# A change to a kernel

A Trainium2 kernel in Tile for eight cores. Each change is traced through the code before it is run; then its result is given, and at the end why.

## The inputs

From the reference program:

~~~python
D_MODEL = 1024
BATCH = 1
SEQ = 256
DEPTH = 2
MIX_A = 512
SGU_GROUPS = 4
SGU_DG = MIX_A // SGU_GROUPS
CHUNK = 128
N_Q_HEADS = 8
N_KV_HEADS = 2
HEAD_DIM = 64
GQ = N_Q_HEADS // N_KV_HEADS
MIX_B = N_Q_HEADS * HEAD_DIM
MIX_WIDTH = MIX_A + MIX_B
WINDOW = 128
BLOCK = 128
N_BUCKETS = 32
MAX_DISTANCE = 128
D_FF = 2816
IN_COLS = 2 * MIX_A + MIX_B + 2 * N_KV_HEADS * HEAD_DIM
EPS = 1e-6
NEG_INF = -1e30
kernel_name = "hybrid_sgu_swa_macaron_encoder"
_drawn_inputs = setup_float32
def setup_float32(seed: int = 0) -> dict:
    key = jax.random.key(0)
    ks = jax.random.split(key, 20)
    f = jnp.float32
    nrm = lambda k, shape, scale: jax.random.normal(k, shape, f) * scale
    gain = lambda k, shape: 1.0 + 0.05 * jax.random.normal(k, shape, f)
    return {
        "x": jax.random.normal(ks[0], (BATCH, SEQ, D_MODEL), f),
        "ffn1_norm": gain(ks[1], (DEPTH, D_MODEL)),
        "ffn1_w_in": nrm(ks[2], (DEPTH, D_MODEL, 2 * D_FF), D_MODEL ** -0.5),
        "ffn1_w_out": nrm(ks[3], (DEPTH, D_FF, D_MODEL), D_FF ** -0.5),
        "mix_norm": gain(ks[4], (DEPTH, D_MODEL)),
        "w_mix_in": nrm(ks[5], (DEPTH, D_MODEL, IN_COLS), D_MODEL ** -0.5),
        "sgu_norm": gain(ks[6], (DEPTH, MIX_A)),
        "sgu_w": nrm(ks[7], (DEPTH, SGU_GROUPS, CHUNK, CHUNK), 0.5 * CHUNK ** -0.5),
        "sgu_b": gain(ks[8], (DEPTH, SGU_GROUPS, CHUNK)),
        "q_norm": gain(ks[9], (DEPTH, HEAD_DIM)),
        "k_norm": gain(ks[10], (DEPTH, HEAD_DIM)),
        "sink": nrm(ks[11], (DEPTH, N_Q_HEADS), 0.5),
        "rel_bias": nrm(ks[12], (N_BUCKETS, N_Q_HEADS), 0.5),
        "w_mix_out": nrm(ks[13], (DEPTH, MIX_WIDTH, D_MODEL), MIX_WIDTH ** -0.5),
        "ffn2_norm": gain(ks[14], (DEPTH, D_MODEL)),
        "ffn2_w_in": nrm(ks[15], (DEPTH, D_MODEL, 2 * D_FF), D_MODEL ** -0.5),
        "ffn2_w_out": nrm(ks[16], (DEPTH, D_FF, D_MODEL), D_FF ** -0.5),
    }
def setup_float32(seed=0):
    import zlib
    import numpy as np
    out = dict(_drawn_inputs(seed))
    spreads = {}
    factors = {'sgu_norm': 3.929, 'q_norm': 8.0, 'k_norm': 8.0, 'sink': 8.0}
    for name, (base, spread) in spreads.items():
        noise = np.random.default_rng([zlib.crc32(name.encode()), seed]).standard_normal(out[name].shape)
        drawn = base * np.exp(spread * noise) if base else spread * noise
        out[name] = __import__('jax').numpy.asarray(drawn.astype(out[name].dtype))
    for name, factor in factors.items():
        out[name] = (out[name] * factor).astype(out[name].dtype)
    return out
def setup_inputs():
    return {k: jnp.asarray(v).astype(jnp.bfloat16) for k, v in setup_float32(0).items()}
~~~

## The kernel

This version passes the check below. Lines that stand in the diff are not repeated here, as marked.

~~~python
import math
import ml_dtypes
import numpy as np
from concourse import mybir
import concourse.bass as bass
BF = mybir.dt.bfloat16
HF = mybir.dt.float16
F32 = mybir.dt.float32
A = mybir.AluOpType
AF = mybir.ActivationFunctionType
AX = mybir.AxisListType
ET = mybir.EngineType
G8 = [list(range(8))]
ALL = ("core_a", "core_b", "hbm")
D = 1024
EPS = 1e-6
GC = math.sqrt(2.0 / math.pi)
def input_shard_spec():
    return {
        "ffn1_w_out": (None, ALL, None),
        "ffn2_w_out": (None, ALL, None),
        "mix_norm": (None, ALL),
        "ffn2_norm": (None, ALL),
        "sgu_norm": (None, ALL),
        "sgu_w": (None, ("core_a", "core_b"), None, None),
        "sgu_b": (None, ("core_a", "core_b"), None),
        "sink": (None, ALL),
        "rel_bias": (None, ALL),
    }
def _bucket(rel):
    nb, max_dist = 16, 128
    ret = (rel > 0).astype(np.int32) * nb
    n = np.abs(rel)
    me = nb // 2
    large = me + (np.log(np.maximum(n, 1).astype(np.float32) / me) / math.log(max_dist / me) * (nb - me)).astype(np.int32)
# ... lines 36 to 53 stand in the diff
    PE, V, S, P = nc.tensor, nc.vector, nc.scalar, nc.gpsimd
# ... lines 55 to 61 stand in the diff
        tc.sbuf_pool(name="sb", bufs=2) as sb,
# ... lines 63 to 77 stand in the diff
        gcol = wp.tile([128, 15], F32, name="gcol")
        wg, wu, wo = {}, {}, {}
        for l in range(2):
            for f in (1, 2):
                wg[f, l] = wp.tile([128, 8, 352], BF, name=f"wg{f}{l}")
                wu[f, l] = wp.tile([128, 8, 352], BF, name=f"wu{f}{l}")
# ... lines 84 to 166 stand in the diff
                    s = cc.sems[sem_i[0]]
                    sem_i[0] += 1
                    inc = cc.remote_dma_broadcast_einops(dst[:], src[:], remote_sem=s, rearrange="R p S f -> S p R f")
                    cc.wait_inc(s, inc, acquire=[dst[:]])
                def ag(dst, src, pat="R p f -> S p R f"):
                    s = cc.sems[sem_i[0]]
                    sem_i[0] += 1
                    inc = cc.remote_dma_broadcast_einops(dst[:], src[:], remote_sem=s, repeat=pat)
                    cc.wait_inc(s, inc, acquire=[dst[:]])
                xin, rows, invc = [None, None], [None, None], [None, None]
                xold, xg = [None, None], [None, None]
                xin0 = [wp.tile([128, 8, 128], HF, name=f"xin0{h}") for h in range(2)]
# ... lines 179 to 224 stand in the diff
                    pu = ps.tile([128, 2, 128], F32, name="pu", tag="u")
                    pu2 = ps.tile([128, 128], F32, name="pu2", tag="u2")
                    def mm(o, w, c):
                        for r in range(8):
                            PE.matmul(o, w[:, r, c[0] : c[1]], xi[:, r, :], start=(r == 0), stop=(r == 7))
                    mm(pg[:, 0, :], g_w, cols[0])
                    iv = invc[h] if rows[h] is None else stat_col(h, True)
                    mm(pg[:, 1, :], g_w, cols[1])
# ... lines 233 to 264 stand in the diff
                    o1 = ps.tile([128, 4, 128], F32, name="o1", tag="o1")
                    for k in range(3):
                        if last:
                            PE.matmul(o0[:].rearrange("p a b -> p (a b)"), hh[:, k, :], w[:, k, 0:512], start=(k == 0), stop=(k == 2))
                            PE.matmul(o1[:].rearrange("p a b -> p (a b)"), hh[:, k, :], w[:, k, 512:1024], start=(k == 0), stop=(k == 2))
                        else:
# ... lines 271 to 467 stand in the diff
                flush(1)
~~~

## The check

Each version is built for the chip and then run in the instruction-level simulator with its race detector on. The run must end, and the outputs must be finite and agree with the reference within bounds. A version can fail by a data race, a semaphore race, a deadlock, NaN or inf, wrong values, a read of memory that it has not written, or a refusal by the build. The simulator fills memory that was never written with NaN and refuses most reads of bytes that still belong to an earlier tile. Tile gives a tile its slot at its first write; tiles of one tag take their slots in the order in which the code first writes them, while other ready work may be reordered; a deadlock over slots is found when the kernel is built. The race detector takes semaphore waits and drains, with what follows from them, as order. Queue order serves between TensorE's matmuls and transposes, except in the row-tile case below; on another engine it does not order a compute instruction's write after an earlier compute instruction's read, whatever the distance. It also counts as data races, when nothing orders them, two engines on one PSUM bank and 32-partition quadrant, reads included; two matmuls from different row tiles of one tiling mode into one bank and quadrant; and two Pool instructions in which different Q7 cores both read or both write the same 16 partitions, the cores being counted from each operand's start partition. A wait on an engine's compute instruction covers its earlier compute instructions. Most reads of SBUF or PSUM bytes last written under another tensor's name are refused, padding included.

## Change 1, to the kernel above

~~~diff
--- before.py
+++ after.py
@@ -36,18 +36,12 @@
     large = np.minimum(large, nb - 1)
     return ret + np.where(n < me, n, large).astype(np.int32)
 def _consts():
-    c = np.zeros((128, 128 + 128 + 512 + 128), np.float32)
-    c[:, 0:128] = np.eye(128)
-    c[:, 128:256] = np.eye(128) * 0.25
+    c = np.zeros((33, 512), np.float32)
     t = np.arange(512) - 255
     b = _bucket(t)
     ok = np.abs(t) <= 128
     for i in range(512):
-        if ok[i]:
-            c[b[i], 256 + i] = 1.0
-        else:
-            c[32, 256 + i] = 1.0
-    c[:, 768:896] = 1.0
+        c[b[i] if ok[i] else 32, i] = 1.0
     return c.astype(ml_dtypes.bfloat16)
 def kernel(tc, ins, outs):
     nc = tc.nc
@@ -55,7 +49,6 @@
     x, out = ins["x"], outs[0]
     const_d = nc.inline_tensor(_consts(), name="k_consts")
     vskew = nc.dram_tensor("vskew", [128, 512], BF, kind="Internal")
-    NF = 5 * 4 * 2 + 10
     with (
         tc.sbuf_pool(name="wp", bufs=1) as wp,
         tc.sbuf_pool(name="rp", bufs=1) as rp,
@@ -63,15 +56,19 @@
         tc.psum_pool(name="ps", bufs=1) as ps,
     ):
         pid = nc.sync.partition_id()
-        ppid = nc.gpsimd.partition_id()
         NSTAGE = 6
         ra = [[rp.tile([128, 8, 128], HF, name=f"ra{s}{h}") for h in range(2)] for s in range(NSTAGE)]
         rg = [[rp.tile([128, 8, 128], HF if s < 5 else BF, name=f"rg{s}{h}") for h in range(2)] for s in range(NSTAGE)]
         rs = [[rp.tile([8, 128], BF, name=f"rs{s}{h}") for h in range(2)] for s in range(NSTAGE - 1)]
         shared = [t[:] for grp in (ra, rg, rs) for pr in grp for t in pr]
-        cst = wp.tile([128, 896], BF, name="cst")
-        ident, ident4 = cst[:, 0:128], cst[:, 128:256]
-        ones = cst[:, 768:896]
+        cst = wp.tile([33, 512], BF, name="cst")
+        ident = wp.tile([128, 128], BF, name="ident")
+        identh = wp.tile([128, 128], HF, name="identh")
+        idhalf = wp.tile([128, 128], HF, name="idhalf")
+        identf = wp.tile([128, 128], F32, name="identf")
+        ones = wp.tile([128, 1], BF, name="ones")
+        mhalf = wp.tile([128, 2], F32, name="mhalf")
+        tiny = wp.tile([128, 4], F32, name="tiny")
         xa = [wp.tile([128, 1024], BF, name=f"xa{h}") for h in range(2)]
         xo = [wp.tile([128, 128], BF, name=f"xo{h}") for h in range(2)]
         grow = wp.tile([15, 128], BF, name="grow")
@@ -84,83 +81,83 @@
                 wo[f, l] = wp.tile([128, 3, 1024], BF, name=f"wo{f}{l}")
         wm = [wp.tile([128, 8, 384], BF, name=f"wm{l}") for l in range(2)]
         wmo = [wp.tile([128, 1024], BF, name=f"wmo{l}") for l in range(2)]
-        wsn = [wp.tile([128, 128], BF, name=f"wsn{l}") for l in range(2)]
+        wsn = wp.tile([128, 2, 128], BF, name="wsn")
         wsT = [wp.tile([128, 128], BF, name=f"wsT{l}") for l in range(2)]
-        gq = [wp.tile([128, 64], BF, name=f"gq{l}") for l in range(2)]
-        gk = [wp.tile([128, 64], BF, name=f"gk{l}") for l in range(2)]
-        gs = [wp.tile([128, 64], BF, name=f"gs{l}") for l in range(2)]
+        gq = wp.tile([128, 2, 64], BF, name="gq")
+        gk = wp.tile([128, 2, 64], BF, name="gk")
+        gs = wp.tile([128, 2, 64], BF, name="gs")
+        gqk = wp.tile([128, 2, 64], F32, name="gqk")
         snk = wp.tile([128, 2], BF, name="snk")
+        nsnk = wp.tile([128, 2], F32, name="nsnk")
         relc = wp.tile([33, 1], BF, name="relc")
         bias = [wp.tile([128, 256], BF, name=f"bias{h}") for h in range(2)]
         vb16 = wp.tile([128, 512], BF, name="vb16")
         Stile = [[wp.tile([128, 257], F32, name=f"S{l}{h}") for h in range(2)] for l in range(2)]
-        def ld_gate(f, l):
+        wq = []
+        def dep(a, b):
+            tc.add_manual_dep(a.ins, b.ins.name, mybir.DependencyInfo(mybir.DependencyClass.Sync, mybir.DependencyReason.DATA), reason="pace")
+        def release(n, inst=None):
+            for _ in range(n):
+                if wq:
+                    i = wq.pop(0)()
+                    if inst is not None:
+                        dep(i, inst)
+        def ld_in(f, l):
             w = ins[f"ffn{f}_w_in"][l, :, :]
-            return [
-                nc.sync.dma_start(out=wg[f, l][:, 4 * c : 4 * c + 4, :], in_=w[512 * c : 512 * c + 512, bass.ds(pid * 352, 352)].rearrange("(r p) c -> p r c", p=128))
-                for c in range(2)
-            ]
-        def ld_up(f, l):
-            w = ins[f"ffn{f}_w_in"][l, :, :]
-            return [
-                nc.sync.dma_start(out=wu[f, l][:, 4 * c : 4 * c + 4, :], in_=w[512 * c : 512 * c + 512, bass.ds(pid * 352 + 2816, 352)].rearrange("(r p) c -> p r c", p=128))
-                for c in range(2)
-            ]
+            def one(t, o, c):
+                return lambda: nc.sync.dma_start(out=t[f, l][:, 4 * c : 4 * c + 4, :], in_=w[512 * c : 512 * c + 512, bass.ds(pid * 352 + o, 352)].rearrange("(r p) c -> p r c", p=128))
+            wq.extend([one(wg, 0, 0), one(wg, 0, 1), one(wu, 2816, 0), one(wu, 2816, 1)])
         def ld_out(f, l):
             w = ins[f"ffn{f}_w_out"][l, :, :]
-            return [
-                nc.sync.dma_start(out=wo[f, l][:, 0:2, :], in_=w[0:256, :].rearrange("(a p) d -> p a d", p=128)),
-                nc.sync.dma_start(out=wo[f, l][32:128, 2, :], in_=w[256:352, :]),
-            ]
+            wq.append(lambda: nc.sync.dma_start(out=wo[f, l][:, 0, :], in_=w[0:128, :]))
+            wq.append(lambda: nc.sync.dma_start(out=wo[f, l][:, 1, :], in_=w[128:256, :]))
+            wq.append(lambda: nc.sync.dma_start(out=wo[f, l][32:128, 2, :], in_=w[256:352, :]))
         def ld_mix(l):
             w = ins["w_mix_in"][l, :, :]
             offs = [1024 + 64 * pid, 1536 + 64 * (pid // 4), 1664 + 64 * (pid // 4), 64 * pid, 512 + 64 * pid, 576 + 64 * pid - 128 * (pid % 2)]
-            r = [
-                nc.sync.dma_start(out=wm[l][:, :, 64 * i : 64 * i + 64], in_=w[:, bass.ds(o, 64)].rearrange("(r p) c -> p r c", p=128))
-                for i, o in enumerate(offs)
-            ]
+            def one(i, o):
+                return lambda: nc.sync.dma_start(out=wm[l][:, :, 64 * i : 64 * i + 64], in_=w[:, bass.ds(o, 64)].rearrange("(r p) c -> p r c", p=128))
+            wq.extend(one(i, o) for i, o in enumerate(offs))
             v = ins["w_mix_out"][l, :, :]
-            r.append(nc.sync.dma_start(out=wmo[l][0:64, :], in_=v[bass.ds(64 * pid, 64), :]))
-            r.append(nc.sync.dma_start(out=wmo[l][64:128, :], in_=v[bass.ds(64 * pid + 512, 64), :]))
-            return r
+            wq.append(lambda: nc.sync.dma_start(out=wmo[l][0:64, :], in_=v[bass.ds(64 * pid, 64), :]))
+            wq.append(lambda: nc.sync.dma_start(out=wmo[l][64:128, :], in_=v[bass.ds(64 * pid + 512, 64), :]))
         with tc.manual_schedule(engines={ET.PE, ET.DVE, ET.Activation, ET.Pool, ET.SP}):
+            V.memset(tiny[:], 0.0)
+            S.activation(tiny[:, 1:2], tiny[:, 0:1], AF.Silu)
+            ld_in(1, 0)
+            ld_out(1, 0)
+            ld_mix(0)
+            for f, l in ((2, 0), (1, 1)):
+                ld_in(f, l)
+                ld_out(f, l)
+            ld_mix(1)
+            ld_in(2, 1)
+            ld_out(2, 1)
             nc.sync.dma_start(out=xa[0][:], in_=x[0, 0:128, :])
-            nc.scalar.dma_start(out=cst[:], in_=const_d[:, :])
-            nc.scalar.dma_start(out=grow[0:8, :], in_=ins["ffn1_norm"][0, :].rearrange("(s p) -> s p", p=128))
-            ld_gate(1, 0)
+            S.dma_start(out=grow[0:8, :], in_=ins["ffn1_norm"][0, :].rearrange("(s p) -> s p", p=128))
+            S.dma_start(out=cst[:], in_=const_d[:, :])
+            S.dma_start(out=relc[0:32, :], in_=ins["rel_bias"][:, :])
+            release(2)
             nc.sync.dma_start(out=xa[1][:], in_=x[0, 128:256, :])
-            ld_up(1, 0)
+            release(2)
             for h in range(2):
                 nc.sync.dma_start(out=xo[h][:], in_=x[0, 128 * h : 128 * h + 128, bass.ds(pid * 128, 128)])
-            ld_out(1, 0)
+            nc.sync.dma_start(out=grow[8:9, :], in_=ins["ffn1_norm"][1:2, bass.ds(pid * 128, 128)])
+            S.dma_start(out=grow[9:11, :], in_=ins["mix_norm"][:, :])
+            S.dma_start(out=grow[11:13, :], in_=ins["ffn2_norm"][:, :])
+            S.dma_start(out=grow[13:15, :], in_=ins["sgu_b"][:, 0, :])
+            release(3)
+            V.memset(ones[:], 1.0)
+            V.memset(mhalf[:], -0.5)
             for f in (1, 2):
                 for l in range(2):
-                    P.memset(wo[f, l][0:32, 2, :], 0.0)
-            P.dma_start(out=grow[8:9, :], in_=ins["mix_norm"][0:1, :])
-            P.dma_start(out=grow[9:10, :], in_=ins["ffn2_norm"][0:1, :])
-            P.dma_start(out=grow[10:11, :], in_=ins["ffn1_norm"][1:2, bass.ds(ppid * 128, 128)])
-            P.dma_start(out=grow[11:12, :], in_=ins["mix_norm"][1:2, :])
-            P.dma_start(out=grow[12:13, :], in_=ins["ffn2_norm"][1:2, :])
-            P.dma_start(out=grow[13:15, :], in_=ins["sgu_b"][:, 0, :])
-            ld_mix(0)
-            P.memset(relc[32:33, :], -1.0e30)
-            P.dma_start(out=relc[0:32, :], in_=ins["rel_bias"][:, :])
-            P.dma_start(out=snk[:], in_=ins["sink"].rearrange("l o -> o l").partition_broadcast(128).rearrange("p o l -> p (o l)"))
-            for l in range(2):
-                P.dma_start(out=gq[l][:], in_=ins["q_norm"][l : l + 1, :].partition_broadcast(128).rearrange("p o l -> p (o l)"))
-                P.dma_start(out=gk[l][:], in_=ins["k_norm"][l : l + 1, :].partition_broadcast(128).rearrange("p o l -> p (o l)"))
-                P.dma_start(out=gs[l][:], in_=ins["sgu_norm"][l : l + 1, :].partition_broadcast(128).rearrange("p o l -> p (o l)"))
-                nc.sync.dma_start(out=wsn[l][:], in_=ins["sgu_w"][l, 0, :, :])
-            ld_gate(2, 0)
-            ld_up(2, 0)
-            ld_out(2, 0)
-            ld_gate(1, 1)
-            ld_up(1, 1)
-            ld_out(1, 1)
-            ld_mix(1)
-            ld_gate(2, 1)
-            ld_up(2, 1)
-            ld_out(2, 1)
+                    V.memset(wo[f, l][0:32, 2, :], 0.0)
+            V.memset(relc[32:33, :], -1.0e30)
+            P.memset(identf[:], 0.0)
+            P.affine_select(out=identf[:], in_=identf[:], compare_op=A.not_equal, fill=1.0, base=0, pattern=[[-1, 128]], channel_multiplier=1)
+            V.tensor_copy(ident[:], identf[:])
+            V.tensor_copy(identh[:], identf[:])
+            V.tensor_scalar(out=idhalf[:], in0=identf[:], scalar1=0.5, scalar2=None, op0=A.mult)
             with tc.collective(replica_groups=G8, shared_outs=shared, sems=len(shared)) as cc:
                 sem_i = [0]
                 def a2a(dst, src):
@@ -179,46 +176,44 @@
                 def init_half(h):
                     pt = ps.tile([128, 8, 128], BF, name=f"pt{h}", tag=("o0", "o1")[h])
                     for r in range(8):
-                        PE.transpose(pt[:, r, :], xa[h][:, 128 * r : 128 * r + 128], ident)
+                        PE.transpose(pt[:, r, :], xa[h][:, 128 * r : 128 * r + 128], ident[:])
                     sq = sb.tile([128, 1024], BF, name="sq0", tag="sq0")
                     ss = sb.tile([128, 1], F32, name="ss0", tag=f"ss0{h}")
                     S.activation(sq[:], xa[h][:], AF.Square, accum_out=ss[:])
                     if h == 0:
                         pgc = ps.tile([128, 8], BF, name="pgc", tag="st")
-                        PE.transpose(pgc[:], grow[0:8, :], cst[0:8, 0:8])
+                        PE.transpose(pgc[:], grow[0:8, :], ident[0:8, 0:8])
                         V.tensor_copy(gcol[:, 0:8], pgc[:])
-                    V.tensor_tensor(out=xin0[h][:], in0=pt[:], in1=gcol[:, 0:8].unsqueeze(2).to_broadcast([128, 8, 128]), op=A.mult)
+                    for c in range(2):
+                        V.tensor_tensor(out=xin0[h][:, 4 * c : 4 * c + 4, :], in0=pt[:, 4 * c : 4 * c + 4, :], in1=gcol[:, 4 * c : 4 * c + 4].unsqueeze(2).to_broadcast([128, 4, 128]), op=A.mult)
                     var = sb.tile([128, 1], F32, name="var0", tag=f"var{h}")
                     V.tensor_scalar(out=var[:], in0=ss[:], scalar1=1.0 / D, scalar2=EPS, op0=A.mult, op1=A.add)
                     iv = sb.tile([128, 1], HF, name="iv0", tag=f"iv{h}")
-                    P.tensor_tensor(out=iv[:], in0=var[:], in1=mhalf[:], op=A.pow)
+                    P.tensor_tensor(out=iv[:], in0=var[:], in1=mhalf[:, 0:1], op=A.pow)
                     invc[h] = iv
                     xin[h] = xin0[h]
                 def init_old(h):
                     px = ps.tile([128, 128], BF, name="px", tag="red")
-                    PE.transpose(px[:], xo[h][:], ident)
+                    PE.transpose(px[:], xo[h][:], ident[:])
                     xold[h] = sb.tile([128, 128], F32, name=f"xold{h}", tag=f"xold{h}")
                     V.tensor_copy(xold[h][:], px[:])
                     xg[h] = sb.tile([128, 128], F32, name=f"xg{h}", tag=f"xg{h}")
-                    V.tensor_scalar(out=xg[h][:], in0=px[:], scalar1=gcol[:, 8:9], scalar2=None, op0=A.mult)
-                mhalf = wp.tile([128, 4], F32, name="mhalf")
-                V.memset(mhalf[:], -0.5)
-                mhalf1 = mhalf
-                mhalf = mhalf[:, 0:1]
-                pend = [None, None]
+                    V.tensor_scalar(out=xg[h][:], in0=px[:], scalar1=gcol[:, 9:10], scalar2=None, op0=A.mult)
+                pend = [[], []]
+                NEXT = {9: 11, 11: 8, 8: 10, 10: 12}
                 def stat_col(h, bf):
                     pst = ps.tile([128, 1], F32, name="pst", tag="st")
-                    PE.matmul(pst[:], rows[h][:], ones[0:8, 0:1], start=True, stop=True)
+                    PE.matmul(pst[:], rows[h][:], ones[0:8, :], start=True, stop=True)
                     var = sb.tile([128, 1], F32, name="var", tag=f"var{h}")
                     V.tensor_scalar(out=var[:], in0=pst[:], scalar1=1.0 / D, scalar2=EPS, op0=A.mult, op1=A.add)
                     iv = sb.tile([128, 1], HF if bf else F32, name="iv", tag=f"iv{h}{bf}")
-                    P.tensor_tensor(out=iv[:], in0=var[:], in1=mhalf, op=A.pow)
+                    P.tensor_tensor(out=iv[:], in0=var[:], in1=mhalf[:, 0:1], op=A.pow)
                     return iv
-                def flush(h):
-                    if pend[h] is not None:
-                        f, pend[h] = pend[h], None
-                        f()
-                def ffn_in(h, f, l, hook):
+                def flush(h, n=9):
+                    for _ in range(n):
+                        if pend[h]:
+                            pend[h].pop(0)()
+                def ffn_in(h, f, l):
                     xi, g_w, u_w = xin[h], wg[f, l], wu[f, l]
                     cols = [(0, 128), (128, 256), (224, 352)]
                     pg = ps.tile([128, 3, 128], F32, name="pg", tag="g")
@@ -233,32 +228,28 @@
                     mm(pg[:, 2, :], g_w, cols[2])
                     mm(pu[:, 0, :], u_w, cols[0])
                     pbc = ps.tile([128, 128], F32, name="pbc", tag="st")
-                    PE.matmul(pbc[:], iv[:].to_broadcast([128, 128]), ident, start=True, stop=True)
+                    PE.matmul(pbc[:], iv[:].to_broadcast([128, 128]), identh[:], start=True, stop=True)
                     ibc = sb.tile([128, 128], HF, name="ibc", tag=f"ibc{h}")
                     S.activation(ibc[:], pbc[:], AF.Copy)
                     mm(pu[:, 1, :], u_w, cols[1])
-                    if hook:
-                        hook()
                     mm(pu2[:], u_w, cols[2])
                     gg = sb.tile([128, 3, 128], HF, name="gg", tag="gg")
                     V.tensor_tensor(out=gg[:], in0=pg[:], in1=ibc[:].unsqueeze(1).to_broadcast([128, 3, 128]), op=A.mult)
-                    th = sb.tile([128, 3, 128], HF, name="th", tag="th")
-                    S.activation(th[:], gg[:], AF.Tanh, scale=0.5)
+                    sl = sb.tile([128, 3, 128], HF, name="sl", tag="sl")
+                    S.activation(sl[:], gg[:], AF.Silu)
                     uu = sb.tile([128, 3, 128], HF, name="uu", tag="uu")
                     V.tensor_tensor(out=uu[:, 0:2, :], in0=pu[:], in1=ibc[:].unsqueeze(1).to_broadcast([128, 2, 128]), op=A.mult)
-                    aa = sb.tile([128, 3, 128], HF, name="aa", tag="aa")
-                    V.scalar_tensor_tensor(out=aa[:], in0=th[:], scalar=1.0, in1=gg[:], op0=A.add, op1=A.mult)
+                    V.tensor_tensor(out=uu[:, 2, :], in0=pu2[:], in1=ibc[:], op=A.mult)
                     hh = sb.tile([128, 3, 128], HF, name="hh", tag="hh")
-                    V.tensor_tensor(out=hh[:, 0:2, :], in0=aa[:, 0:2, :], in1=uu[:, 0:2, :], op=A.mult)
-                    V.tensor_tensor(out=uu[:, 2, :], in0=pu2[:], in1=ibc[:], op=A.mult)
-                    V.tensor_tensor(out=hh[:, 2, :], in0=aa[:, 2, :], in1=uu[:, 2, :], op=A.mult)
+                    V.tensor_tensor(out=hh[:], in0=sl[:], in1=uu[:], op=A.mult)
                     return hh
-                def evac_send(h, st, o0, o1):
+                def evac_send(h, st, o0, o1, n1):
                     po = sb.tile([128, 8, 128], HF, name="po", tag=f"po{h}")
-                    S.activation(po[:, 0:4, :], o0[:], AF.Copy)
-                    V.tensor_copy(po[:, 4:8, :], o1[:])
+                    V.tensor_copy(po[:, 0:4, :], o0[:])
+                    ev = S.activation(po[:, 4:8, :], o1[:], AF.Copy)
                     a2a(ra[st][h], po)
-                def ffn_out(h, f, l, st, last):
+                    release(n1, ev)
+                def ffn_out(h, f, l, st, last, mid=None):
                     hh = hhs[h]
                     w = wo[f, l]
                     o0 = ps.tile([128, 4, 128], F32, name="o0", tag="o0")
@@ -271,197 +262,221 @@
                             for d in range(8):
                                 o = (o0, o1)[d // 4]
                                 PE.matmul(o[:, d % 4, :], w[:, k, 128 * d : 128 * d + 128], hh[:, k, :], start=(k == 0 and d % 4 == 0), stop=(k == 2 and d % 4 == 3))
-                    evac_send(h, st, o0, o1)
+                        if k == 1 and mid:
+                            mid()
+                    evac_send(h, st, o0, o1, 2)
                 def reduce_to_next(h, st, idn, gi):
-                    def run():
+                    box = []
+                    def part1():
                         red = ps.tile([128, 128], F32, name="red", tag="red")
                         for s in range(8):
-                            PE.matmul(red[:], idn, ra[st][h][:, s, :], start=(s == 0), stop=(s == 7))
+                            PE.matmul(red[:], idn[:], ra[st][h][:, s, :], start=(s == 0), stop=(s == 7))
                         xs = sb.tile([128, 128], HF, name="xs", tag=f"xs{h}")
-                        V.scalar_tensor_tensor(out=xs[:], in0=red[:], scalar=gcol[:, gi : gi + 1], in1=xg[h][:], op0=A.mult, op1=A.add)
+                        ev = V.scalar_tensor_tensor(out=xs[:], in0=red[:], scalar=gcol[:, gi : gi + 1], in1=xg[h][:], op0=A.mult, op1=A.add)
                         ag(rg[st][h], xs)
+                        release(1, ev)
                         xn = sb.tile([128, 128], F32, name="xn", tag=f"xold{h}")
                         V.tensor_tensor(out=xn[:], in0=red[:], in1=xold[h][:], op=A.add)
                         sq = sb.tile([128, 128], BF, name="sq", tag=f"sq{h}")
                         S.activation(sq[:], xn[:], AF.Square)
+                        box.append((xn, sq))
+                    def part2():
+                        xn, sq = box[0]
                         prow = ps.tile([1, 128], F32, name="prow", tag="st")
-                        PE.matmul(prow[:], ones[:, 0:1], sq[:], start=True, stop=True)
+                        PE.matmul(prow[:], ones[:], sq[:], start=True, stop=True)
                         row = sb.tile([1, 128], BF, name="row", tag=f"row{h}")
                         S.activation(row[:], prow[:], AF.Copy)
                         ag(rs[st][h], row, "R p f -> S (R p) f")
                         xold[h] = xn
-                        if gi < 12:
+                        if gi != 12:
+                            ng = NEXT[gi]
                             xg[h] = sb.tile([128, 128], F32, name="xgn", tag=f"xg{h}")
-                            V.tensor_scalar(out=xg[h][:], in0=xn[:], scalar1=gcol[:, gi + 1 : gi + 2], scalar2=None, op0=A.mult)
+                            S.activation(xg[h][:], xn[:], AF.Copy, scale=gcol[:, ng : ng + 1])
                         else:
                             pxt = ps.tile([128, 128], F32, name="pxt", tag="red")
                             PE.transpose(pxt[:], xn[:], identf[:])
                             xg[h] = sb.tile([128, 128], F32, name="xT", tag=f"xg{h}")
                             V.tensor_copy(xg[h][:], pxt[:])
                         xin[h], rows[h] = rg[st][h], rs[st][h]
-                    return run
+                    return [part1, part2]
                 def reduce_final(h, st):
                     def run():
                         red = ps.tile([128, 128], F32, name="red", tag="red")
                         for s in range(8):
-                            PE.matmul(red[:], ident4, ra[st][h][:, s, :], start=(s == 0), stop=(s == 7))
+                            PE.matmul(red[:], idhalf[:], ra[st][h][:, s, :], start=(s == 0), stop=(s == 7))
                         xs = sb.tile([128, 128], BF, name="xs", tag=f"xsf{h}")
                         V.tensor_tensor(out=xs[:], in0=red[:], in1=xg[h][:], op=A.add)
                         ag(rg[st][h], xs)
                         nc.sync.dma_start(out=out[0, 128 * h : 128 * h + 128, :], in_=rg[st][h][:].rearrange("p a b -> p (a b)"))
-                    return run
+                    return [run]
                 hhs = [None, None]
-                def do_ffn(f, l, st, gi, last=False):
+                def do_ffn(f, l, st, gi, last=False, between=None):
                     for h in range(2):
                         flush(h)
-                        hhs[h] = ffn_in(h, f, l, lambda: flush(1 - h))
-                        ffn_out(h, f, l, st, last)
-                        pend[h] = reduce_final(h, st) if last else reduce_to_next(h, st, ident4, gi)
+                        hhs[h] = ffn_in(h, f, l)
+                        flush(1 - h, 1)
+                        ffn_out(h, f, l, st, last, lambda: flush(1 - h))
+                        if between and h == 0:
+                            between()
+                        pend[h] = reduce_final(h, st) if last else reduce_to_next(h, st, idhalf, gi)
                 def do_mix(l, st, gi):
-                    pp, qkT, vbt, yy, cat = [None] * 2, [None] * 2, [None] * 2, [None] * 2, [None] * 2
-                    rr = [None] * 2
+                    pp, qkT, vbt, zz, yy, catT, rr, kqp = ([None] * 2 for _ in range(8))
+                    S.activation(tiny[:, 1:2], tiny[:, 0:1], AF.Exp)
                     def m1(h):
-                        pin = ps.tile([128, 384], F32, name="pin", tag="g")
-                        iv = None
+                        pa = ps.tile([128, 192], F32, name="pina", tag="g")
+                        pz = ps.tile([128, 192], F32, name="pinz", tag="u2")
                         for r in range(8):
-                            PE.matmul(pin[:], xin[h][:, r, :], wm[l][:, r, :], start=(r == 0), stop=(r == 7))
-                            if r == 3:
-                                iv = stat_col(h, False)
-                        pr = sb.tile([128, 384], F32, name="pr", tag=f"pr{h}")
-                        S.activation(pr[:], pin[:], AF.Copy, scale=iv[:])
-                        pp[h] = pr
-                        cat[h] = sb.tile([128, 128], HF, name="cat", tag=f"cat{h}")
-                    def qk(h):
+                            PE.matmul(pa[:], xin[h][:, r, :], wm[l][:, r, 0:192], start=(r == 0), stop=(r == 7))
+                        iv = stat_col(h, False)
+                        for r in range(8):
+                            PE.matmul(pz[:], xin[h][:, r, :], wm[l][:, r, 192:384], start=(r == 0), stop=(r == 7))
+                        pp[h] = sb.tile([128, 192], F32, name="pr", tag=f"pr{h}")
+                        S.activation(pp[h][:], pa[:], AF.Copy, scale=iv[:])
+                        zz[h] = sb.tile([128, 192], F32, name="zz", tag=f"zz{h}")
+                        S.activation(zz[h][:], pz[:], AF.Copy, scale=iv[:])
+                        catT[h] = sb.tile([128, 128], HF, name="catT", tag=f"catT{h}")
+                    def qk1(h):
                         pr = pp[h]
                         ssq = sb.tile([128, 3], F32, name="ssq", tag=f"ssq{h}")
                         rr[h] = (ssq, sb.tile([128, 3], F32, name="rrr", tag=f"rrr{h}"))
                         junk = sb.tile([128, 128], BF, name="junk", tag="junk")
-                        for i in range(2):
+                        for i in (1, 0):
                             a = pr[:, 64 * i : 64 * i + 64]
                             V.scalar_tensor_tensor(out=junk[:, 0:64], in0=a, scalar=1.0, in1=a, op0=A.mult, op1=A.mult, accum_out=ssq[:, i : i + 1])
                         V.tensor_scalar(out=ssq[:, 0:2], in0=ssq[:, 0:2], scalar1=1.0 / 64, scalar2=EPS, op0=A.mult, op1=A.add)
-                        P.tensor_tensor(out=rr[h][1][:, 0:2], in0=ssq[:, 0:2], in1=mhalf1[:, 0:2], op=A.pow)
+                        P.tensor_tensor(out=rr[h][1][:, 0:2], in0=ssq[:, 0:2], in1=mhalf[:, 0:2], op=A.pow)
                         vbt[h] = sb.tile([128, 64], HF, name="vbt", tag=f"vbt{h}")
                         V.tensor_copy(vbt[h][:], pr[:, 128:192])
+                    def qk2(h):
+                        pr = pp[h]
                         qkn = sb.tile([128, 128], HF, name="qkn", tag=f"qkn{h}")
-                        V.scalar_tensor_tensor(out=qkn[:, 64:128], in0=pr[:, 64:128], scalar=rr[h][1][:, 1:2], in1=gk[l][:], op0=A.mult, op1=A.mult)
-                        V.scalar_tensor_tensor(out=qkn[:, 0:64], in0=pr[:, 0:64], scalar=rr[h][1][:, 0:1], in1=gq[l][:], op0=A.mult, op1=A.mult)
+                        S.activation(qkn[:, 0:64], pr[:, 0:64], AF.Copy, scale=rr[h][1][:, 0:1])
+                        V.scalar_tensor_tensor(out=qkn[:, 64:128], in0=pr[:, 64:128], scalar=rr[h][1][:, 1:2], in1=gqk[:, l, :], op0=A.mult, op1=A.mult)
                         pT = ps.tile([64, 2, 128], HF, name="pqkT", tag="u")
+                        PE.transpose(pT[:, 0, :], qkn[:, 0:64], identh[:])
                         PE.transpose(pT[:, 1, :], qkn[:, 64:128], identh[:])
-                        PE.transpose(pT[:, 0, :], qkn[:, 0:64], identh[:])
                         qkT[h] = sb.tile([64, 2, 128], HF, name="qkT", tag=f"qkT{h}")
                         V.tensor_copy(qkT[h][:], pT[:])
-                    def sgu(h):
-                        pr = pp[h]
-                        z = pr[:, 192:384]
+                    def sgu1(h):
                         z2 = sb.tile([128, 192], F32, name="z2", tag="z2")
-                        S.activation(z2[:], z, AF.Square)
+                        S.activation(z2[:], zz[h][:], AF.Square)
                         V.tensor_scalar(out=z2[:], in0=z2[:], scalar1=0.044715, scalar2=1.0, op0=A.mult, op1=A.add)
-                        V.tensor_tensor(out=z2[:], in0=z2[:], in1=z, op=A.mult)
+                        V.tensor_tensor(out=z2[:], in0=z2[:], in1=zz[h][:], op=A.mult)
                         tz = sb.tile([128, 192], F32, name="tz", tag="tz")
                         S.activation(tz[:], z2[:], AF.Tanh, scale=GC)
-                        y = sb.tile([128, 192], F32, name="y", tag="y")
-                        V.scalar_tensor_tensor(out=y[:], in0=tz[:], scalar=1.0, in1=z, op0=A.add, op1=A.mult)
+                        yy[h] = tz
+                    def sgu2(h):
+                        y = sb.tile([128, 192], F32, name="y", tag=f"y{h}")
+                        V.scalar_tensor_tensor(out=y[:], in0=yy[h][:], scalar=1.0, in1=zz[h][:], op0=A.add, op1=A.mult)
+                        yy[h] = y
                         ssq, rv = rr[h]
                         junk = sb.tile([128, 128], BF, name="junk", tag="junk")
                         V.scalar_tensor_tensor(out=junk[:], in0=y[:, 64:192], scalar=1.0, in1=y[:, 64:192], op0=A.mult, op1=A.mult, accum_out=ssq[:, 2:3])
                         V.tensor_scalar(out=ssq[:, 2:3], in0=ssq[:, 2:3], scalar1=1.0 / 128, scalar2=4 * EPS, op0=A.mult, op1=A.add)
-                        P.tensor_tensor(out=rv[:, 2:3], in0=ssq[:, 2:3], in1=mhalf, op=A.pow)
+                        P.tensor_tensor(out=rv[:, 2:3], in0=ssq[:, 2:3], in1=mhalf[:, 0:1], op=A.pow)
+                    def sgu3(h):
+                        y, rv = yy[h], rr[h][1]
                         vn = sb.tile([128, 64], HF, name="vn", tag="vn")
-                        V.scalar_tensor_tensor(out=vn[:], in0=y[:, 64:128], scalar=rv[:, 2:3], in1=gs[l][:], op0=A.mult, op1=A.mult)
+                        V.scalar_tensor_tensor(out=vn[:], in0=y[:, 64:128], scalar=rv[:, 2:3], in1=gs[:, l, :], op0=A.mult, op1=A.mult)
                         psg = ps.tile([128, 64], F32, name="psg", tag="st")
                         PE.matmul(psg[:], wsT[l][:], vn[:], start=True, stop=True)
-                        V.scalar_tensor_tensor(out=cat[h][:, 0:64], in0=psg[:], scalar=gcol[:, 13 + l : 14 + l], in1=y[:, 0:64], op0=A.add, op1=A.mult)
-                    pexp, rden = [None] * 2, [None] * 2
+                        cs = sb.tile([128, 64], HF, name="cs", tag="cs")
+                        V.scalar_tensor_tensor(out=cs[:], in0=psg[:], scalar=gcol[:, 13 + l : 14 + l], in1=y[:, 0:64], op0=A.add, op1=A.mult)
+                        pcs = ps.tile([64, 128], HF, name="pcs", tag="st")
+                        PE.transpose(pcs[:], cs[:], identh[:])
+                        V.tensor_copy(catT[h][0:64, :], pcs[:])
+                    pexp, den = [None] * 2, [None] * 2
                     def att_s(h):
-                        psc = ps.tile([128, 256], F32, name="psc", tag="u2")
+                        psc = ps.tile([128, 256], F32, name="psc", tag=("g", "u2")[h])
                         for b in range(2):
                             PE.matmul(psc[:, 128 * b : 128 * b + 128], qkT[h][:, 0, :], qkT[b][:, 1, :], start=True, stop=True)
                         St = Stile[l][h]
-                        V.tensor_tensor(out=St[:, 0:256], in0=psc[:], in1=bias[h][:], op=A.add)
                         nm = sb.tile([128, 1], F32, name="nm", tag=f"nm{h}")
-                        V.tensor_reduce(out=nm[:], in_=St[:], axis=AX.X, op=A.max, negate=True)
+                        V.tensor_tensor_reduce(out=St[:, 0:256], in0=psc[:], in1=bias[h][:], op0=A.add, op1=A.min, scale=1.0, scalar=nsnk[:, l : l + 1], accum_out=nm[:])
                         pexp[h] = sb.tile([128, 257], HF, name="pexp", tag=f"pexp{h}")
-                        den = sb.tile([128, 1], F32, name="den", tag=f"den{h}")
-                        S.activation(pexp[h][:], St[:], AF.Exp, bias=nm[:], accum_out=den[:])
-                        rden[h] = sb.tile([128, 1], F32, name="rden", tag=f"rden{h}")
-                        V.reciprocal(rden[h][:], den[:])
+                        den[h] = sb.tile([128, 1], F32, name="den", tag=f"den{h}")
+                        S.activation(pexp[h][:], St[:], AF.Exp, bias=nm[:], scale=-1.0, accum_out=den[h][:])
                     def att_o(h):
+                        rden = sb.tile([128, 1], F32, name="rden", tag=f"rden{h}")
+                        V.reciprocal(rden[:], den[h][:])
+                        pn = sb.tile([128, 256], HF, name="pn", tag=f"pn{h}")
+                        V.tensor_scalar(out=pn[:], in0=pexp[h][:, 0:256], scalar1=rden[:], scalar2=None, op0=A.mult)
                         ppT = ps.tile([128, 2, 128], HF, name="ppT", tag="u")
                         for b in range(2):
-                            PE.transpose(ppT[:, b, :], pexp[h][:, 128 * b : 128 * b + 128], identh[:])
-                        pT = sb.tile([128, 2, 128], HF, name="pT", tag="pT")
+                            PE.transpose(ppT[:, b, :], pn[:, 128 * b : 128 * b + 128], identh[:])
+                        pT = sb.tile([128, 2, 128], HF, name="pT", tag=f"pT{h}")
                         S.activation(pT[:], ppT[:], AF.Copy)
-                        po = ps.tile([128, 64], F32, name="pao", tag="st")
+                        po = ps.tile([128, 128], F32, name="pao", tag="red")
                         for b in range(2):
-                            PE.matmul(po[:], pT[:, b, :], vbt[b][:], start=(b == 0), stop=(b == 1))
-                        V.tensor_scalar(out=cat[h][:, 64:128], in0=po[:], scalar1=rden[h][:], scalar2=None, op0=A.mult)
+                            PE.matmul(po[64:128, :], vbt[b][:], pT[:, b, :], start=(b == 0), stop=(b == 1))
+                        V.tensor_copy(catT[h][64:128, :], po[64:128, :])
                     def mout(h):
-                        pc = ps.tile([128, 128], HF, name="pc", tag="st")
-                        PE.transpose(pc[:], cat[h][:], identh[:])
-                        cT = sb.tile([128, 128], HF, name="cT", tag="cT")
-                        V.tensor_copy(cT[:], pc[:])
                         o0 = ps.tile([128, 4, 128], F32, name="o0", tag="o0")
                         o1 = ps.tile([128, 4, 128], F32, name="o1", tag="o1")
                         for d in range(8):
                             o = (o0, o1)[d // 4]
-                            PE.matmul(o[:, d % 4, :], wmo[l][:, 128 * d : 128 * d + 128], cT[:], start=True, stop=True)
-                        evac_send(h, st, o0, o1)
+                            PE.matmul(o[:, d % 4, :], wmo[l][:, 128 * d : 128 * d + 128], catT[h][:], start=True, stop=True)
+                        evac_send(h, st, o0, o1, 2)
                     flush(0)
                     m1(0)
-                    qk(0)
+                    qk1(0)
+                    flush(1, 1)
+                    sgu1(0)
+                    qk2(0)
                     flush(1)
-                    sgu(0)
+                    sgu2(0)
                     m1(1)
-                    qk(1)
+                    sgu3(0)
+                    qk1(1)
+                    sgu1(1)
+                    qk2(1)
                     att_s(0)
-                    sgu(1)
+                    att_s(1)
+                    sgu2(1)
                     att_o(0)
+                    sgu3(1)
                     mout(0)
-                    att_s(1)
                     att_o(1)
                     mout(1)
+                    S.activation(tiny[:, 1:2], tiny[:, 0:1], AF.Silu)
                     for h in range(2):
-                        pend[h] = reduce_to_next(h, st, ident, gi)
+                        pend[h] = reduce_to_next(h, st, identh, gi)
                 def setup_small():
+                    S.dma_start(out=gq[:], in_=ins["q_norm"][:, :].partition_broadcast(128))
+                    S.dma_start(out=gk[:], in_=ins["k_norm"][:, :].partition_broadcast(128))
+                    S.dma_start(out=gs[:], in_=ins["sgu_norm"][:, :].partition_broadcast(128))
+                    S.dma_start(out=snk[:], in_=ins["sink"].rearrange("l o -> o l").partition_broadcast(128).rearrange("p o l -> p (o l)"))
+                    S.dma_start(out=wsn[:], in_=ins["sgu_w"][:, 0, :, :].rearrange("l p q -> p l q"))
                     pgc = ps.tile([128, 15], BF, name="pgc2", tag="st")
-                    PE.transpose(pgc[:], grow[:], cst[0:15, 0:15])
+                    PE.transpose(pgc[:], grow[:], ident[0:15, 0:15])
                     V.tensor_copy(gcol[:, 8:13], pgc[:, 8:13])
                     V.tensor_scalar(out=gcol[:, 13:15], in0=pgc[:, 13:15], scalar1=0.5, scalar2=None, op0=A.mult)
                     init_old(0)
                     init_old(1)
+                    pv = ps.tile([128, 512], F32, name="pv", tag="red")
+                    PE.matmul(pv[:], relc[:].to_broadcast([33, 128]), cst[:], start=True, stop=True)
+                    V.tensor_scalar(out=vb16[:], in0=pv[:], scalar1=-1.0, scalar2=None, op0=A.mult)
+                    nc.sync.dma_start(out=vskew[:, :], in_=vb16[:])
+                    for h in range(2):
+                        nc.sync.dma_start(out=bias[h][:], in_=bass.AP(vskew, 255 - 128 * h, [[511, 128], [1, 256]]))
                 def setup_mix():
-                    pv = ps.tile([128, 512], F32, name="pv", tag="red")
-                    PE.matmul(pv[:], relc[:].to_broadcast([33, 128]), cst[0:33, 256:768], start=True, stop=True)
-                    V.tensor_copy(vb16[:], pv[:])
-                    w = nc.sync.dma_start(out=vskew[:, :], in_=vb16[:])
-                    for h in range(2):
-                        src = bass.AP(vskew, 255 - 128 * h, [[511, 128], [1, 256]])
-                        nc.sync.dma_start(out=bias[h][:], in_=src)
                     for l in range(2):
                         pw = ps.tile([128, 128], BF, name="pw", tag="st")
-                        PE.transpose(pw[:], wsn[l][:], ident)
+                        PE.transpose(pw[:], wsn[:, l, :], ident[:])
                         V.tensor_scalar(out=wsT[l][:], in0=pw[:], scalar1=0.5, scalar2=None, op0=A.mult)
-                        V.tensor_scalar(out=gq[l][:], in0=gq[l][:], scalar1=0.125, scalar2=None, op0=A.mult)
+                    V.tensor_scalar(out=nsnk[:], in0=snk[:], scalar1=-1.0, scalar2=None, op0=A.mult)
+                    V.scalar_tensor_tensor(out=gqk[:], in0=gq[:], scalar=-0.125, in1=gk[:], op0=A.mult, op1=A.mult)
+                    for l in range(2):
                         for h in range(2):
-                            V.tensor_copy(Stile[l][h][:, 256:257], snk[:, l : l + 1])
-                identf = wp.tile([128, 128], F32, name="identf")
-                identh = wp.tile([128, 128], HF, name="identh")
+                            V.tensor_copy(Stile[l][h][:, 256:257], nsnk[:, l : l + 1])
                 init_half(0)
-                V.tensor_copy(identf[:], ident)
-                V.tensor_copy(identh[:], ident)
                 init_half(1)
-                hhs[0] = ffn_in(0, 1, 0, None)
-                ffn_out(0, 1, 0, 0, False)
-                setup_small()
-                pend[0] = reduce_to_next(0, 0, ident4, 8)
-                hhs[1] = ffn_in(1, 1, 0, lambda: flush(0))
-                ffn_out(1, 1, 0, 0, False)
-                pend[1] = reduce_to_next(1, 0, ident4, 8)
+                release(6)
+                do_ffn(1, 0, 0, 9, between=setup_small)
                 setup_mix()
-                do_mix(0, 1, 9)
-                do_ffn(2, 0, 2, 10)
-                do_ffn(1, 1, 3, 11)
+                do_mix(0, 1, 11)
+                do_ffn(2, 0, 2, 8)
+                do_ffn(1, 1, 3, 10)
                 do_mix(1, 4, 12)
                 do_ffn(2, 1, 5, 0, last=True)
                 flush(0)
~~~

### Trace

1. Hunks in order.
- `_consts` shrinks to [33, 512].
- `NF` and `ppid` go.
- `cst` becomes [33, 512]; `ident`, `identh`, `idhalf`, `identf`, `ones`, `mhalf`, `tiny` become own tiles.
- `wsn`, `gq`, `gk`, `gs` merge both layers; `gqk` and `nsnk` are new.
- Weight loads become closures in a list `wq`, issued by `release(n, inst)`.
- The start-up DMAs move to SP and ACT, and the `grow` rows are permuted.
- `init_half`, `init_old` and `stat_col` use the new tiles.
- `flush` takes a count, and `pend` holds lists.
- `ffn_in` uses Silu instead of Tanh.
- `evac_send` and part 1 of `reduce_to_next` call `release`; `ffn_out` gets `mid`.
- `do_mix` splits its stages, negates scores and builds `catT` directly.
- Set-up is regrouped, and `release(6)` stands before the first FFN.

2. Who writes the new constants? `P.memset(identf...)` and `affine_select` build `identf`; three V instructions derive `ident`, `identh` and `idhalf` from it. `ones` and `mhalf` are memset, and `tiny` is memset before `S.activation(tiny[:, 1:2], tiny[:, 0:1], AF.Silu)`. All precede `init_half`, so this part closes.

3. Are the `grow` indices consistent? Rows: 0–7 ffn1 layer 0, 8 ffn1 layer 1, 9–10 mix, 11–12 ffn2, 13–14 sgu_b. `NEXT = {9: 11, 11: 8, 8: 10, 10: 12}` walks mix0, ffn2-0, ffn1-1, mix1, ffn2-1. The calls pass 9, 11, 8, 10, 12. `init_old` uses column 9, the gain its first reduction uses. The numbers agree.

4. Is the 0.5 factor kept? Before, tanh gave (1+tanh)·g = 2·silu(g), and `ident4` of 0.25 served. Now silu is exact and `idhalf` gives 0.5, the same product. The mixer keeps weight 1 with `identh`.

5. Do the negated scores come out right? `gqk` is −0.125·gq·gk, so `psc` holds −score; `vb16` is −bias. `St` is −(s+b), with −sink in column 256. The minimum seeded by `nsnk` is −max, and `scale=-1.0, bias=nm` gives exp(s−max). Masked columns hold +1e30 and yield 0. This rests on `scalar` seeding the minimum in `tensor_tensor_reduce`, which the Trainium skill does not say.

6. PSUM tags are o0, o1, st, red, g, u, u2: seven. The largest new tiles are `pv`, 512 fp32 = 2048 bytes, and `psc`, 1024 bytes, each within a bank. `po[64:128, :]` has M = 64 at column position 64, and V copies partitions 64–127 to 64–127. Tags `g` and `u2` of `m1(1)` are read by ACT before `att_s` writes them again. No circular slot need shows.

7. The paced loads remain. Does each load get released, in code order, before the matmul that reads it? First, the queue. `ld_in` appends 4, `ld_out` 3, `ld_mix` 6 + 2 = 8.
- (1,0): entries 0–6.
- mix 0: 7–14.
- (2,0): 15–21.
- (1,1): 22–28.
- mix 1: 29–36.
- (2,1): in 37–40, out 41–43.
There are 44 entries. Entry 43 is `wo[f, l][32:128, 2, :]` of (2,1).

8. Releases up to the first mixer. Start-up `release(2)`, `release(2)`, `release(3)` make 7, all of (1,0). `release(6)` makes 13. `do_ffn(1,0)`, h = 0: both flushes are empty; `evac_send(..., 2)` makes 15. For h = 1: `flush(0, 1)` runs part 1, whose `release(1, ev)` makes 16; `mid` runs part 2, which releases nothing; evacuation makes 18.

9. `do_mix(0)`: needs 7–14, already out. `flush(0)` is empty, `flush(1, 1)` makes 19, and the two `mout` calls make 21 and 23.

10. `do_ffn(2,0)`: `flush(0)` runs both parts of the mixer's pending work, making 24. `ffn_in` needs 15–18. `flush(1, 1)` makes 25, and `ffn_out` needs 19–21. Evacuation 27; at h = 1, `flush(0, 1)` 28; evacuation 30. The margin is comfortable.

11. `do_ffn(1,1)`: `flush(0)` is empty, since both parts were popped during h = 1 above. `ffn_in` needs up to 25, with 30 out. `flush(1, 1)` makes 31, `ffn_out` needs up to 28. Then 33, 34, 36.

12. `do_mix(1)`: `m1` reads `wm` entries 29–34, and 36 are out. `flush(1, 1)` makes 37, so `wmo` entries 35 and 36 are out before `mout(0)`. The two evacuations make 39 and 41.

13. `do_ffn(2,1)`, h = 0: `flush(0)` runs part 1 and part 2, making 42. `ffn_in` needs 37–40, satisfied. `flush(1 - h, 1)` runs one part 1, making 43, so entries 0–42 are out. Then `ffn_out(0, 2, 1, 5, True, ...)` runs k = 0 on entry 41 and k = 1 on entry 42. `mid` flushes part 2 of half 1, with no release. At k = 2 it executes `PE.matmul(..., hh[:, k, :], w[:, k, 0:512], ...)` with K = 128, reading partitions 0–127 of `wo[2, 1][:, 2, :]`. Partitions 0–31 have the memset; partitions 32–127 are written only by entry 43, still in `wq`.

14. Could another call release it earlier? The only `release` calls are the four at top level, the one in `evac_send` and the one in `part1`, all counted. The next is `evac_send(h, st, o0, o1, 2)`, after the k loop in `ffn_out`. That issues entry 43 with a dependency on the evacuation copy. Tile tracks dependencies in traced order, so the late DMA is a write after the read, not its producer. The tile `wo21` is `wp` storage with one name, and nothing else fills those rows.

15. Could that region be harmless? The column split 0–128, 128–256, 224–352 makes rows 32–127 of the third block the real weights 256–351, so they are multiplied by live `hh`. Unwritten SBUF holds NaN in the simulator, and the read itself is of bytes never written.

16. Remaining places. `setup_small` writes `vb16`, then `vskew`, then reads `bias` by tracked tiles. `wsn`, `gq`, `gk`, `snk` are loaded before `setup_mix` reads them. In `mout` the evacuation reads follow the matmuls. Nothing earlier is certain to fail.

17. Weighing: the late last `wo` load is met on every schedule, because code order places the first read before the only write. A secondary doubt is the seeding of `tensor_tensor_reduce`. The forecast is a failure by reading never-written weights in half 0 of the last FFN; NaN in the output would be its consequence.

Verdict before the run: it reads memory that it has not written, or goes out of bounds (chance of passing: 4 in 100).

### Result

The version read memory that it had not written, or went out of bounds.

~~~text
concourse.bass_interp.WorkerFailure: Worker process crashed during simulation: 1 (exit code 1), 2 (exit code 1), 3 (exit code 1), 4 (exit code 1), 5 (exit code 1), 6 (exit code 1), 7 (exit code 1), 8 (exit code 1)
Worker 1 raised RuntimeError: Attempt to read data for sbuf tensor wo21_167 (id: 65) accessed memory that's partially uninitialized
(The other workers' errors are in this exception's `raised`, and on stderr.)
~~~

## Trying a fix

Steps 13 and 14 found this: tensor `wo21` in the message is `wo[2, 1]`, whose rows 32 to 127 of block 2 come only from entry 43, while 43 entries, 0 to 42, are out. A repair can supply one earlier release; one more in `release(6)` before the first FFN shifts every later count by one.

~~~diff
--- before.py
+++ after.py
@@ -472,5 +472,5 @@
                 init_half(0)
                 init_half(1)
-                release(6)
+                release(7)
                 do_ffn(1, 0, 0, 9, between=setup_small)
                 setup_mix()
~~~

The start now issues 14 entries, and `flush(1 - h, 1)` in half 0 of the last FFN issues the 44th before `ffn_out` reads it. The DMA is then an earlier write that the matmuls wait for. Every other load moves no later, into its own tile, and `release` stops on an empty queue, so neither space nor slots change. What stays open is hidden behind the crash: the seeding of `tensor_tensor_reduce`, fp16 accuracy, or a race reported at the end. Chance of passing: 83 in 100.

The patched version passed the check.

The run confirms that one more release before the first FFN cures the fault in the simulator; the patched version was not run on a chip. It gives up a little pacing: entry 13, `wmo[0][0:64, :]`, no longer depends on half 0's first evacuation, and later queued loads each go out one place sooner. A `release(1)` just before the last `do_ffn` would also supply the missing entry.

## Why change 1 failed

The rule comes from the code and the run: weight bytes must be written, in program order, before a matmul reads them, so a queue of loads needs enough releases before each first read. Before the change, `ld_out(2, 1)` issued its DMAs directly, ahead of any matmul. The result would be wrong on a chip too: the load is traced after the read, so half 0 would multiply by whatever bytes the memory held (not run).

The trace in hindsight. Step 13 decided it, with the counts of steps 7 to 12, which recount correctly. Step 6 has one false phrase, "The largest new tiles are `pv`": `pv` and `psc` stood before at the same sizes; the new PSUM names are `pina`, `pinz` (768 bytes a partition each) and `pcs`. Its conclusion on space is untouched. The doubt left in step 5, that `scalar` seeds the minimum in `tensor_tensor_reduce`, rested on a guess. The patched version keeps that line and agreed with the reference, so the line does no harm in the simulator. That does not prove the seeding, because `nm` only shifts the exponents and the division by `den` cancels the shift. Step 1 lists `identh`, `identf` and `mhalf` among the tiles that become their own, but they were tiles of their own before. Step 16 says that `setup_small` reads `bias` by tracked tiles; it loads `bias` from `vskew`, which is a DRAM tensor and not a pool tile. Neither slip touches the forecast.

To carry over. When weight loads move from direct issue into a queue drained by paced release calls, number the entries and count the releases before each first read, down to the last entry and the first half that uses it.
